# A change to a kernel

A Trainium2 kernel in Tile. Each change is traced through the code before it is run; then its result is given, and at the end why.

## The inputs

From the reference program:

~~~python
D_MODEL = 1024
BATCH = 1
SEQ = 256
DEPTH = 2
CTX_LEN = 256
GRID_W = 64
QBLK = 128
ROPE_BASE = 10000.0
NORM_EPS = 1e-6
NEG_INF = -1e30
SWA_HEADS = 8
SWA_KV_HEADS = 2
SWA_HEAD_DIM = 64
SWA_WINDOW = 128
MLA_HEADS = 8
MLA_Q_RANK = 256
MLA_KV_RANK = 128
MLA_NOPE_DIM = 64
MLA_ROPE_DIM = 32
MLA_V_DIM = 64
DIFF_HEADS = 8
DIFF_HEAD_DIM = 64
DIFF_EPS = 1e-5
N_GROUPS = 4
EXPERTS_PER_GROUP = 8
N_EXPERTS = N_GROUPS * EXPERTS_PER_GROUP
TOP_K = 2
EXPERT_FF = 512
MOE_BLK = 128
AB_IN_WIDTHS = (SWA_HEADS * SWA_HEAD_DIM, SWA_KV_HEADS * SWA_HEAD_DIM, SWA_KV_HEADS * SWA_HEAD_DIM, MLA_Q_RANK, MLA_KV_RANK, MLA_ROPE_DIM)
AB_IN_WIDTH = 512 + 128 + 128 + 256 + 128 + 32
AB_OUT_WIDTH = SWA_HEADS * SWA_HEAD_DIM + MLA_HEADS * MLA_V_DIM
DIFF_IN_WIDTHS = (DIFF_HEADS * 2 * DIFF_HEAD_DIM, DIFF_HEADS * 2 * DIFF_HEAD_DIM, DIFF_HEADS * 2 * DIFF_HEAD_DIM)
DIFF_IN_WIDTH = 3 * DIFF_HEADS * 2 * DIFF_HEAD_DIM
DIFF_OUT_WIDTH = DIFF_HEADS * 2 * DIFF_HEAD_DIM
~~~

The reference program's inputs, by name, type and shape:

~~~text
x: float32 [1, 256, 1024]
c: float32 [1, 1024]
ctx: float32 [1, 256, 1024]
c_ctx: float32 [1024]
norm_mix: float32 [2, 1024]
norm_ffn: float32 [2, 1024]
ada_w: float32 [2, 1024, 6144]
ada_b: float32 [2, 6144]
ab_w_in: float32 [1, 1024, 1184]
mla_q_norm: float32 [1, 256]
mla_w_uq: float32 [1, 256, 768]
mla_kv_norm: float32 [1, 128]
mla_w_ukv: float32 [1, 128, 1024]
swa_sink: float32 [1, 8]
ab_w_out: float32 [1, 1024, 1024]
diff_w_in: float32 [1, 1024, 3072]
diff_lambda_q1: float32 [1, 64]
diff_lambda_k1: float32 [1, 64]
diff_lambda_q2: float32 [1, 64]
diff_lambda_k2: float32 [1, 64]
diff_subln: float32 [1, 128]
diff_w_out: float32 [1, 1024, 1024]
router_group_w: float32 [2, 1024, 4]
router_group_b: float32 [2, 4]
router_expert_w: float32 [2, 1024, 32]
router_expert_b: float32 [2, 32]
expert_w1: float32 [2, 32, 1024, 512]
expert_w3: float32 [2, 32, 1024, 512]
expert_w2: float32 [2, 32, 512, 1024]
final_norm: float32 [1024]
~~~

## The kernel

This version passes the check below. Parts that the changes do not touch are left out, as marked.

~~~python
import math
from contextlib import ExitStack
import numpy as np
import concourse.bass as bass
import concourse.tile as tile
from concourse import mybir
from concourse._compat import with_exitstack
F32 = mybir.dt.float32
F32R = mybir.dt.float32r
BF = mybir.dt.bfloat16
I32 = mybir.dt.int32
AF = mybir.ActivationFunctionType
ALU = mybir.AluOpType
AX = mybir.AxisListType
E = mybir.EngineType
P = 128
D = 1024
KC = 8
SEQ = 256
NTOK = 512
NE = 32
EPS = 1e-6
DEPS = 1e-5
MLA_SCALE = 96.0 ** -0.5
LAMBDA_INIT = 0.8 - 0.6 * math.exp(-0.3)
SM = {}
# ... lines 27 to 32 left out
NSM = _o
CN = {}
# ... lines 35 to 39 left out
NCN = _o
NS = 24
ADL = 3
DWO = (4, 5, 6, 8, 0, 7, 9, 1, 10, 2, 11, 3)
ADO = {0: (0, 1), 1: (2, 3, 4), 2: (5,), 3: (6,), 4: (7,)}
NFIX = (4, 4)
# ... lines 46 to 51 left out
    tiles = []
# ... lines 53 to 59 left out
TILES = [_tiles(4, (128,) + (96,) * 3 + (64,) * 7, "EBACEBCDBCE"), _tiles(4, (96,) + (64,) * 6, "ECEBECECE")]
NTS = [len(ts) for ts in TILES]
COLS = [[rw_ for t in ts for rw_ in t] for ts in TILES]
assert all(all(sum(w for _, w in t) == P for t in ts) for ts in TILES)
assert all(sorted(r for r, _ in c) == list(range(NE)) for c in COLS)
def _segs(tiles):
    res, c = [], 0
    for t in tiles:
        o, s = 0, []
        for _, w in t:
            s.append((c, o, w))
            c, o = c + 1, o + w
        res.append(s)
    return res
SEGS = [_segs(ts) for ts in TILES]
GROUPS = [[[0]] + [list(range(i, min(i + 2, n))) for i in range(1, n, 2)] for n in NTS]
class Buf:
    def __init__(self, tile_, shape, dt):
        self.t = tile_
        n = int(np.prod(shape))
        v = tile_[:, 0:n]
        if dt is not F32:
            v = v.bitcast(dt)
        if len(shape) == 2:
            v = v.rearrange("p (a b) -> p a b", a=shape[0])
        elif len(shape) == 3:
            v = v.rearrange("p (a b c) -> p a b c", a=shape[0], b=shape[1])
        self.v = v
@with_exitstack
def model_kernel(ctx: ExitStack, tc: tile.TileContext, xin, small, cst, ada0, adaw, win, wuq, wukv, wout0, dwin,
                 wout1, ew, out):
    nc = tc.nc
    PE, ACT, DVE, GP, SP = nc.tensor, nc.scalar, nc.vector, nc.gpsimd, nc.sync
    PSUM = bass.MemoryType.PSUM
    cp = ctx.enter_context(tc.tile_pool(name="cp", bufs=1))
    sp = ctx.enter_context(tc.tile_pool(name="sp", bufs=NS))
    up = ctx.enter_context(tc.tile_pool(name="up", bufs=9))
    tp = ctx.enter_context(tc.tile_pool(name="tp", bufs=6))
    psa = ctx.enter_context(tc.tile_pool(name="psa", bufs=4, space=PSUM))
    psb = ctx.enter_context(tc.tile_pool(name="psb", bufs=3, space=PSUM))
    psc = ctx.enter_context(tc.tile_pool(name="psc", bufs=1, space=PSUM))
# ... lines 101 to 104 left out
    def S(shape, dt=F32, kind="data"):
        st_[kind] += 1
        assert st_["data"] + st_["w"] <= NS, st_
        return Buf(sp.tile([P, 2048], F32, tag="s", name="s"), shape, dt)
    def free(n):
        st_["data"] -= n
    def freew(n):
        st_["w"] -= n
        pump()
    def budget(n):
        st_["budget"] = n
        pump()
    def plan(key, src, part=None):
        order[key] = len(stream)
        stream.append((key, src, part))
    def emit():
        key, src, part = stream[st_["next"]]
        assert not limits or st_["next"] < limits[0], key
        st_["next"] += 1
        if part != 1:
            ready[key] = S((2048,), kind="w").t
        b = ready[key]
        src = src() if callable(src) else src
        if part is not None:
            src, b = (x[:, part * 1024:(part + 1) * 1024] for x in (src, b))
        dst = b[:, 0:src.shape[1]] if len(src.shape) == 2 else b.rearrange("p (a n) -> p a n", a=src.shape[1])
        SP.dma_start(out=dst, in_=src)
    def pump():
        end = limits[0] if limits else len(stream)
        while st_["next"] < end:
            least = beyond[1] if beyond and st_["next"] >= beyond[0] else 0
            if stream[st_["next"]][2] != 1 and st_["w"] >= NS - max(st_["budget"], st_["data"], least):
                break
            emit()
    def use(key):
        while st_["next"] <= order[key]:
            emit()
        return ready.pop(key)
    def U(shape=(512,), dt=F32):
        return up.tile([P] + list(shape), dt, tag="u", name="u")
    def T(shape=(8,), dt=F32):
        return tp.tile([P] + list(shape), dt, tag="t", name="t")
    def psA():
        return psa.tile([P, 512], F32, tag="A", name="psA")
    def psB():
        return psb.tile([P, 512], F32, tag="B", name="psB")
    def psC():
        return psc.tile([P, 512], F32, tag="C", name="psC")
    sm = cp.tile([P, NSM - P], F32, name="sm")
    cs = {}
    def smv(n):
        return sm[:, SM[n][0]:SM[n][1]]
    def csv(n):
        return cs[0][:, CN[n][0]:CN[n][1]]
    def plan_moe(l):
        def src(c, i):
            if c < NFIX[l]:
                return ew[l, c, i]
            def f():
                if (l, c) not in eregs:
                    eregs[l, c] = nc.values_load(eid_i[0:1, c:c + 1], engines=[E.SP], min_val=0, max_val=NE - 1)
                return ew[l, bass.ds(eregs[l, c], 1), i].rearrange("a p n -> (a p) n")
            return f
# ... lines 168 to 175 left out
    def plan_ada(l, part, ks=range(KC)):
        for k in ks:
            plan(("ada", l, part, k), adaw[l, k * P:(k + 1) * P, part * 2048:(part + 1) * 2048])
    def plan_mod(md):
        for k in range(4):
            plan(("ada", 1, -md, k), adaw[1, 2 * k * P:2 * (k + 1) * P, md * D:(md + 1) * D]
                 .rearrange("(a p) n -> p a n", p=P))
# ... lines 183 to 215 left out
    for _ in range(6):
        emit()
    identR = cp.tile([P, P], F32R, name="identR")
    ident = identR.bitcast(F32)
    iota1 = smv("iota")
    eid_i = cp.tile([P, NE], I32, name="eid_i")
    cnE = cp.tile([P, 2, NE], F32, name="cnE")
    ones2 = cp.tile([P, 2], F32, name="ones2")
    DVE.memset(ones2, 1.0 / D)
    ones1 = cp.tile([P, 1], F32, name="ones1")
    DVE.memset(ones1, 1.0)
    onesM = ones1.to_broadcast([P, P])
    epst = cp.tile([P, 2], F32, name="epst")
# ... lines 229 to 232 left out
    UB = cp.tile([P, P], BF, name="UB")
    onesB = cp.tile([P, P], BF, name="onesB")
    DVE.memset(onesB, 1.0)
    zerosB = cp.tile([P, 76], BF, name="zerosB")
    DVE.memset(zerosB, 0.0)
    negsink = cp.tile([P, 8], F32, name="negsink")
    desc = cp.tile([P, 8], F32, name="desc")
    DVE.tensor_copy(identR, idt)
    sc2 = T((KC, 2))
    scS = cp.tile([P, KC, 32], F32, name="scS")
    ACT.activation(sc2.rearrange("p k s -> p (k s)"), smv("cT"), AF.Silu)
    DVE.tensor_copy(scS.rearrange("p k (s r) -> p k s r", s=2), sc2[:, :, :, None].to_broadcast([P, KC, 2, 16]))
    modT = cp.tile([P, 2, 6, KC, 2], F32, name="modT")
    Amod = cp.tile([P, 2, 2, KC, 2], F32, name="Amod")
# ... lines 247 to 263 left out
    def ada_a(c):
        w = use(("ada0", c)).rearrange("p (k n) -> p k n", k=KC)
        ps = psC()
        for k in range(KC):
            j = 32 * (k % 4)
            PE.matmul(ps[j:j + 32, 0:256], scS[:, k, :], w[:, k, :], start=(k < 4), stop=(k >= 4))
        freew(1)
        ev = U((256,))
        ACT.copy(ev, ps[:, 0:256])
        return ev
    def ada_b(c, ev):
        ps = psB()
        for m in range(2):
            PE.transpose(ps[:, m * P:(m + 1) * P], ev[:, m * P:(m + 1) * P], ident)
        md = modT[:, 0, 0:2, c, :]
        DVE.tensor_reduce(out=md, in_=ps[:, 0:256].rearrange("p (m j s r) -> p m s j r", m=2, j=4, s=2)[:, :, :, :, 0],
                          axis=AX.X, op=ALU.add)
        DVE.tensor_tensor(md, md, adab[:, 0, 0:2, c:c + 1].to_broadcast([P, 2, 2]), ALU.add)
        DVE.scalar_tensor_tensor(out=Amod[:, 0, 0, c, :], in0=modT[:, 0, 1, c, :], scalar=1.0,
                                 in1=gT[:, 0, c:c + 1].to_broadcast([P, 2]), op0=ALU.add, op1=ALU.mult)
# ... lines 284 to 302 left out
    fillq = [(0, 1, k) for k in range(KC)] + [(0, 2, k) for k in range(KC)] + [(1, 0, k) for k in range(ADL)]
    def fill(n=1):
        for _ in range(n):
            if 1 in ada_ps:
                ada_end()
            if fillq:
                ada_step(*fillq.pop(0))
    def fill_all():
        fill(len(fillq) + 1)
    HALF = (slice(0, SEQ), slice(SEQ, NTOK))
    def split(hi, lo, src, eng=DVE, first=None):
        if first is None:
            ACT.copy(hi, src)
        else:
            first.tensor_copy(hi, src)
        eng.tensor_tensor(lo, src, hi.bitcast(F32), ALU.subtract)
    def mm3(ps, n, lhs, rhs):
        for k in range(n):
            lh, ll = lhs(k)
            rh, rl = rhs(k)
            PE.matmul(ps, lh, rh, start=(k == 0), stop=False)
            PE.matmul(ps, lh, rl, start=False, stop=False)
            PE.matmul(ps, ll, rh, start=False, stop=(k == n - 1))
    class Splits:
        def __init__(self, specs):
            self.specs, self.made, self.i, self.j = specs, [], 0, 0
# ... lines 329 to 350 left out
        def make(self):
            n = self.i
            while self.i == n and n < len(self.specs):
                self.step()
        def get(self, more=True):
            if not self.made:
                self.make()
            r = self.made.pop(0)
            if more:
                self.make()
            return r
    def proj_step(pss, ws2, k, rhs, n):
        for j in range(len(pss)):
            s = slice((j % 2) * P, (j % 2 + 1) * P)
            wh, wl = (x[:, k, s] for x in ws2[j // 2])
            rh, rl = rhs(k)
            o = pss[j][:, 0:n]
            PE.matmul(o, wh, rh, start=(k == 0), stop=False)
            PE.matmul(o, wh, rl, start=False, stop=False)
            PE.matmul(o, wl, rh, start=False, stop=(k == KC - 1))
    xT = [S((4, NTOK)), S((4, NTOK))]
    xmap = {c: xT[c // 4].v[:, c % 4, :] for c in range(KC)}
    def xc(c):
        return xmap[c]
    rstd0 = cp.tile([P, 4], F32, name="rstd0")
# ... lines 376 to 383 left out
    def xtrans(t, h):
        ps = psB()
        for q in range(4):
            PE.transpose(ps[:, q * P:(q + 1) * P], xtok[t // 2].v[:, t % 2, (4 * h + q) * P:(4 * h + q + 1) * P], ident)
        DVE.tensor_copy(xT[h].v[:, :, t * P:(t + 1) * P], ps.rearrange("p (q n) -> p q n", q=4))
# ... lines 389 to 393 left out
    dg = U((4, P))
# ... lines 395 to 400 left out
    free(2)
    def h_mul(l, c, pr):
        xa = U()
        for s in range(2):
            DVE.scalar_tensor_tensor(out=xa[:, HALF[s]], in0=xc(c)[:, HALF[s]], scalar=Amod[:, l, 0, c, s:s + 1],
                                     in1=pr[s], op0=ALU.mult, op1=ALU.mult)
        return xa
    def h_hi(l, c, xa, hi):
        for s in range(2):
            ACT.activation(hi[:, HALF[s]], xa[:, HALF[s]], AF.Identity, bias=modT[:, l, 0, c, s:s + 1])
    def h_lo(l, c, xa, hi, lo, gp=False):
        for s in range(2):
            hs, b = HALF[s], modT[:, l, 0, c, s:s + 1]
            if s and gp:
                GP.tensor_scalar(xa[:, hs], xa[:, hs], b, None, op0=ALU.add)
                GP.tensor_tensor(lo[:, hs], xa[:, hs], hi[:, hs].bitcast(F32), ALU.subtract)
            else:
                DVE.scalar_tensor_tensor(out=lo[:, hs], in0=xa[:, hs], scalar=b, in1=hi[:, hs].bitcast(F32),
                                         op0=ALU.add, op1=ALU.subtract)
# ... lines 420 to 429 left out
    def kr_step(c, pk):
        for j in range(4):
            PE.matmul(pk[32 * j:32 * j + 32, :], krw[:, c + j, :], xas.pop(c + j), start=(c == 0), stop=(c == 4))
# ... lines 433 to 462 left out
    DVE.tensor_copy(UB, csv("U"))
    def rope_lat(ps, dst, p0, cosn, sinn):
        t = U((SEQ,))
        r = U((SEQ,))
        DVE.tensor_tensor(t[p0:P], ps[p0:P, 0:SEQ], csv(cosn)[p0:P], ALU.mult)
        for q in range(p0 // 32, 4):
            a, b = slice(32 * q, 32 * q + 32), slice(32 * (q ^ 1), 32 * (q ^ 1) + 32)
            DVE.tensor_tensor(r[b], ps[a, 0:SEQ], csv(sinn)[a], ALU.mult)
        DVE.tensor_tensor(dst[p0:P, 0:SEQ], t[p0:P], r[p0:P], ALU.add)
    Y = S((4, NTOK))
    def proj(ws, j):
        ps = psB()
        s = slice(j * P, (j + 1) * P)
        mm3(ps, KC, lambda k: (ws[0][:, k, s], ws[1][:, k, s]), hc3)
        return ps
# ... lines 478 to 486 left out
    X = S((4, NTOK), F32R)
    Z = S((4, NTOK), F32R)
# ... lines 489 to 491 left out
    def latent_sums(n, qs):
        if not pqs:
            pqs.append(psA())
        for t in range(4):
            for i, q in enumerate(qs):
                PE.matmul(pqs[0][:, n + 2 * t:n + 2 * t + 2], q[:, t * P:(t + 1) * P], ones2, start=(i == 0),
                          stop=(i == len(qs) - 1))
    def latent_stats():
        pq = pqs[0]
        rqv = T((2, 4))
        for n, m in ((0, D / 256), (1, D / 128)):
            ACT.activation(rqv[:, n, :], pq[:, 8 * n:8 * n + 8].rearrange("p (t r) -> p t r", r=2)[:, :, 0], AF.Sqrt,
                           bias=epst[:, 0:1], scale=m)
        ACT.activation(T((1,)), epst[:, 0:1], AF.Exp)
        DVE.reciprocal(rqv, rqv)
        for n in range(2):
            dgs.append(U((4, P)))
            DVE.tensor_tensor(dgs[n], ident[:, None, :].to_broadcast([P, 4, P]),
                              rqv[:, n, :, None].to_broadcast([P, 4, P]), ALU.mult)
    def latents():
        pr = [psA(), psA()]
        for n in range(2):
            PE.matmul(pr[n], onesM, dgs[n].rearrange("p t n -> p (t n)"), start=True, stop=True)
        for j in range(2):
            DVE.scalar_tensor_tensor(out=Y.v[:, j, :], in0=Y.v[:, j, :], scalar=smv("qn")[:, j:j + 1], in1=pr[0],
                                     op0=ALU.mult, op1=ALU.mult)
            split(X.v[:, j, :], X.v[:, 2 + j, :], Y.v[:, j, :])
        DVE.scalar_tensor_tensor(out=Y.v[:, 2, :], in0=Y.v[:, 2, :], scalar=smv("kvn"), in1=pr[1], op0=ALU.mult,
                                 op1=ALU.mult)
        split(kvn3[0], kvn3[1], Y.v[:, 2, :])
    krb, krs = T((2,)), U()
    def kr_shift():
        pb = psB()
        for c in range(KC):
            j = 32 * (c % 4)
            PE.matmul(pb[j:j + 32, 0:2], krw[:, c, :], modT[:, 0, 0, c, :], start=(c < 4), stop=(c >= 4))
        DVE.tensor_copy(krb, pb[:, 0:2])
        for s in range(2):
            ACT.activation(krs[:, HALF[s]], pk[:, HALF[s]], AF.Identity, bias=krb[:, s:s + 1])
    def rope32(ps, ps2, dst):
        ACT.copy(dst[:, SEQ:], ps[:, SEQ:])
        t = U((2, SEQ))
        DVE.tensor_tensor(t[:, 0, :], ps[:, 0:SEQ], csv("cosB"), ALU.mult)
        DVE.tensor_tensor(t[:, 1, :], ps2[:, 0:SEQ], csv("sinB"), ALU.mult)
        DVE.tensor_tensor(dst[:, 0:SEQ], t[:, 0, :], t[:, 1, :], ALU.add)
    def kr_sum():
        ps, ps2 = psB(), psA()
        PE.matmul(ps, csv("sel"), krs, start=True, stop=True)
        PE.matmul(ps2[:, 0:SEQ], csv("sel2"), krs[:, 0:SEQ], start=True, stop=True)
        rope32(ps, ps2, Y.v[:, 3, :])
    kvn3 = [Z.v[:, n, :] for n in (0, 3)]
    lates, nlate = [], [0]
    def late(*a):
        lates.append(a)
        if len(lates) > 1:
            nlate[0] += 1
            split(*lates.pop(0), DVE if nlate[0] in (99,) else GP)
# ... lines 549 to 641 left out
    def unit_pv(u, PT):
# ... lines 643 to 660 left out
        DVE.tensor_tensor(lo[:, w], ps[:, 0:nq * P], hi[:, w].bitcast(F32), ALU.subtract)
    def run_units(units, scores, maxs, exps, scale, transpose, pv, fills, hook, prime=0, ex=None):
        n = len(units)
        mx, pts, PT = {}, {}, {}
# ... lines 665 to 735 left out
    def av_turn():
        ps = psB()
        for t in range(4):
            PE.transpose(ps[:, t * P:(t + 1) * P], avt[:, t * P:(t + 1) * P], ident)
        ACT.copy(Y.v[:, 0, :], ps)
    ex0 = {}
    def first(i):
        u = units[i]
        ex0[i] = unit_exp(u, *unit_max(u, unit_scores(u)))
    def hl_out(ps, hi, lo):
        ACT.copy(hi, ps)
        DVE.tensor_tensor(lo, ps, hi.bitcast(F32), ALU.subtract)
    def up_q(ps, blk, n):
        s = slice(blk * P, (blk + 1) * P)
        mm3(ps[:, 0:n], 2, lambda k: (wq[0][:, k, s], wq[1][:, k, s]),
            lambda k: (X.v[:, k, 0:n], X.v[:, 2 + k, 0:n]))
# ... lines 752 to 780 left out
    def early0(i):
        if i == 7:
            oT.append([S((KC, SEQ), F32R) for _ in range(2)])
        if i == 13:
            free(5)
            budget(17)
        if i in (15, 17, 19, 21):
            Wo.step(GP)
# ... lines 789 to 792 left out
    def stat_acc(acc, c, s):
        if c == 0:
            ACT.activation(acc, xc(c)[:, HALF[s]], AF.Square)
        else:
            sq = U((SEQ,))
            ACT.activation(sq, xc(c)[:, HALF[s]], AF.Square)
            DVE.tensor_tensor(acc, acc, sq, ALU.add)
    def rstd_tok(sq, bank=None):
        ps = (bank or psB)()
        PE.matmul(ps[:, 0:4], onesB, zerosB[:, 0:4], start=True, stop=False)
        for i, q in enumerate(sq):
            for t in range(2):
                PE.matmul(ps[:, 2 * t:2 * t + 2], q[:, t * P:(t + 1) * P], ones2, start=False,
                          stop=(i == len(sq) - 1 and t == 1))
        sd = T((4,))
        ACT.activation(sd[:, 0:2], ps[:, 0:4].rearrange("p (t r) -> p t r", r=2)[:, :, 0], AF.Sqrt,
                       bias=epst[:, 0:1])
        DVE.reciprocal(sd[:, 2:4], sd[:, 0:2])
        return sd[:, 2:4]
    def rstd_diag(rs):
        dg = U((2, P))
        for t in range(2):
            ACT.activation(dg[:, t, :], ident, AF.Copy, scale=rs[:, t:t + 1])
        return dg
    def rstd_spread(dg):
        ps = psB()
        for t in range(2):
            PE.matmul(ps[:, t * P:(t + 1) * P], onesM, dg[:, t, :], start=True, stop=True)
        return ps[:, 0:SEQ]
    def out_block(l, ws, c, s, oc, dst=None):
        ps = psA()
        n = slice((c % 2) * P, (c % 2 + 1) * P)
        mm3(ps[:, 0:SEQ], KC, lambda k: (ws[0][:, k, n], ws[1][:, k, n]), lambda k: oc(k, s))
        DVE.scalar_tensor_tensor(out=xc(c)[:, HALF[s]] if dst is None else dst, in0=ps[:, 0:SEQ],
                                 scalar=modT[:, l, 2, c, s:s + 1], in1=xc(c)[:, HALF[s]], op0=ALU.mult, op1=ALU.add)
    rw = smv("rw").rearrange("p (l k n) -> p l k n", l=2, k=KC)
    rb = smv("rb").rearrange("p (l n) -> p l n", l=2)
    PG = cp.tile([P, 4, 2 * NE], F32, name="PG")
    posm = cp.tile([P, 4, NE], F32, name="posm")
    Ghl = cp.tile([P, 4, NE, 2], F32R, name="Ghl")
    cnts = cp.tile([P, NE], F32, name="cnts")
    ev = cp.tile([P, 5, NE], F32, name="ev")
    ab = cp.tile([P, 4, NE], BF, name="ab")
    it = cp.tile([P, 4], F32, name="it")
    ii = cp.tile([P, 2], I32, name="ii")
    TT, RD = DVE.tensor_tensor, DVE.tensor_reduce
    d4 = desc[:, None, 0:4].to_broadcast([P, 2, 4])
    hi_t, lo_t = {}, {}
    rbias = cp.tile([P, 2, 36], F32, name="rbias")
    class Half:
        def __init__(self, l, s, ps, last=True):
            self.l, self.s, self.ps, self.last = l, s, None, last
            self.bank = ps
            self.rwa = U((KC, 36))
            rwb = U((KC, 36))
            TT(self.rwa, rw[:, l, :, :], Amod[:, l, 1, :, s:s + 1].to_broadcast([P, KC, 36]), ALU.mult)
            TT(rwb, rw[:, l, :, :], modT[:, l, 3, :, s:s + 1].to_broadcast([P, KC, 36]), ALU.mult)
            self.rwb = rwb
            self.sq = []
            self.xt, self.brow, self.xas = [], [], {}
        def squares(self, c):
            sq = U((SEQ,))
            ACT.activation(sq, xc(c)[:, HALF[self.s]], AF.Square)
            if c % 2 == 0:
                xa = U((2, SEQ))
                self.xas[c], self.xas[c + 1] = xa[:, 0, :], xa[:, 1, :]
            ACT.activation(self.xas[c], xc(c)[:, HALF[self.s]], AF.Copy,
                           scale=Amod[:, self.l, 1, c, self.s:self.s + 1])
            if 0 < c < 7:
                GP.tensor_tensor(self.sq[0], self.sq[0], sq, ALU.add)
            else:
                self.sq.append(sq)
        def products(self, c):
# ... lines 866 to 873 left out
            if c == 0:
                PE.matmul(ps[:, 0:76], onesB, zerosB, start=True, stop=False)
            if c in (2, 3):
                pb = psB()
                for q in range(4):
                    k = 4 * (c - 2) + q
                    PE.transpose(pb[:, q * P:(q + 1) * P],
                                 modT[:, self.l, 3, k, self.s:self.s + 1].to_broadcast([P, P]), ident)
                self.brow.append(U())
                ACT.copy(self.brow[-1], pb)
            if c == KC - 1:
                self.sums(0, 1)
            for t in range(2):
                PE.matmul(ps[:, 36 * t:36 * t + 36], xc(c)[:, HALF[self.s]][:, t * P:(t + 1) * P], self.rwa[:, c, :],
                          start=False, stop=False)
            if c == KC - 1:
                self.sums(1, 2)
            if c in (4, KC - 1):
                k0 = 0 if c == 4 else 4
                self.xt += [psB(), psB() if c == 4 else psA()]
                for t in range(2):
                    for q in range(4):
                        PE.matmul(self.xt[k0 // 2 + t][:, q * P:(q + 1) * P], self.xas[k0 + q][:, t * P:(t + 1) * P],
                                  ident, start=(q == 0 or not self.last), stop=not self.last, is_transpose=True)
        def sums(self, a, b):
            for i in range(a, b):
                for t in range(2):
                    PE.matmul(self.ps[:, 72 + 2 * t:74 + 2 * t], self.sq[i][:, t * P:(t + 1) * P], ones2,
                              start=False, stop=(i == 1 and t == 1))
    def ffn_in(h, torder):
        l, s, ps = h.l, h.s, h.ps
        t0 = 2 * s
        sd = T((4,))
        ACT.activation(sd[:, 0:2], ps[:, 72:76].rearrange("p (t r) -> p t r", r=2)[:, :, 0], AF.Sqrt,
                       bias=epst[:, 0:1])
        DVE.reciprocal(sd[:, 2:4], sd[:, 0:2])
        rs = sd[:, 2:4]
        rt = U((2, 256))
        lg = rt[:, :, 200:236]
        for t in range(2):
            DVE.scalar_tensor_tensor(out=lg[:, t, :], in0=ps[:, 36 * t:36 * t + 36], scalar=rs[:, t:t + 1],
                                     in1=rbias[:, s, :], op0=ALU.mult, op1=ALU.add)
        hi_t[s], lo_t[s] = S((2, D), F32R), S((2, D), F32R)
        cols = (slice(0, 512), slice(512, D))
        hs = {}
        def h_hi(t, q):
            ACT.copy(hi_t[s].v[:, t, cols[q]], hs[t, q])
        def h_lo(t, q, eng):
            eng.tensor_tensor(lo_t[s].v[:, t, cols[q]], hs[t, q], hi_t[s].v[:, t, cols[q]].bitcast(F32), ALU.subtract)
        last = t0 + 1 == torder[-1]
        def ps_lo(t, q):
            DVE.scalar_tensor_tensor(out=lo_t[s].v[:, t, cols[q]], in0=h.xt[2 * q + t], scalar=rs[:, t:t + 1],
                                     in1=hi_t[s].v[:, t, cols[q]].bitcast(F32), op0=ALU.mult, op1=ALU.subtract)
        if last:
            dg = U((2, P))
            for t in range(2):
                ACT.activation(dg[:, t, :], ident, AF.Copy, scale=sd[:, t:t + 1])
            for q in (1, 0):
                for t in range(2):
                    PE.matmul(h.xt[2 * q + t], dg[:, t, :], h.brow[q], start=False, stop=True)
            for q in (1, 0):
                for t in range(2):
                    ACT.activation(hi_t[s].v[:, t, cols[q]], h.xt[2 * q + t], AF.Copy, scale=rs[:, t:t + 1])
        else:
            for t in range(2):
                hs[t, 1] = U()
                ACT.activation(hs[t, 1], h.xt[2 + t], AF.Copy, scale=rs[:, t:t + 1])
                GP.tensor_tensor(hs[t, 1], hs[t, 1], h.brow[1], ALU.add)
            for t in range(2):
                h_hi(t, 1)
                h_lo(t, 1, GP)
        yield
        R = lambda a, n: rt[:, :, a:a + n]
        G = lambda a: rt[:, :, a:a + 32].rearrange("p t (g e) -> p t g e", g=4)
        g = lg[:, :, 0:4]
        e4 = lg[:, :, 4:36].rearrange("p t (g e) -> p t g e", g=4)
        gmax, t1, ps_, gs, gt1, gt2, pm1, pm2 = (R(n, 1) for n in range(8))
        ohg, eqg, m4, t4 = R(12, 4), R(16, 4), R(20, 4), R(24, 4)
        tq, oh1, oh2, px, pe = (G(n) for n in (28, 60, 92, 124, 160))
        gx = R(156, 4)
        b4 = lambda a: a.to_broadcast([P, 2, 4])
        b8 = lambda a: a[:, :, :, None].to_broadcast([P, 2, 4, 8])
        d84 = desc[:, None, None, :].to_broadcast([P, 2, 4, 8])
        RD(out=m4, in_=e4, axis=AX.X, op=ALU.max)
        RD(out=gmax, in_=g, axis=AX.X, op=ALU.max)
        TT(tq, e4, b8(m4), ALU.is_equal)
        TT(eqg, g, b4(gmax), ALU.is_equal)
        TT(tq, tq, d84, ALU.mult)
        TT(eqg, eqg, d4, ALU.mult)
        RD(out=t4, in_=tq, axis=AX.X, op=ALU.max)
# ... lines 964 to 975 left out
        TT(ab[:, t0:t0 + 2, :].rearrange("p t (g e) -> p t g e", g=4), oh1, oh2, ALU.add)
        if last:
            ps_lo(0, 1)
        for t in range(0 if last else 2):
            hs[t, 0] = U()
            DVE.scalar_tensor_tensor(out=hs[t, 0], in0=h.xt[t], scalar=rs[:, t:t + 1], in1=h.brow[0], op0=ALU.mult,
                                     op1=ALU.add)
            h_hi(t, 0)
            h_lo(t, 0, DVE)
        yield
        pp = (psA if last else psB)()[:, 0:128].rearrange("p (t n) -> p t n", t=4)
        for t in range(2):
            before = torder[:torder.index(t0 + t)]
            for i, b in enumerate(before):
                PE.matmul(pp[:, t, :], onesB, ab[:, b, :], start=(i == 0), stop=False)
            PE.matmul(pp[:, t, :], UB, ab[:, t0 + t, :], start=not before, stop=True)
        if last:
            for i, b in enumerate(torder):
                PE.matmul(pp[:, 2, :], onesB, ab[:, b, :], start=(i == 0), stop=(i == len(torder) - 1))
        DVE.scalar_tensor_tensor(out=PG[:, t0:t0 + 2, 0:NE], in0=pp[:, 0:2, :], scalar=1.0, in1=ab[:, t0:t0 + 2, :],
                                 op0=ALU.add, op1=ALU.mult)
        if last:
            DVE.tensor_copy(cnts, pp[:, 2, :])
        if t0 == torder[0]:
            ohS[0] = S((2, 1024), F32R)
        group_oh(l, 0, len(torder), PG, slice(t0, t0 + 2))
        if last:
            for t, q in ((0, 0), (1, 0), (1, 1)):
                ps_lo(t, q)
# ... lines 1005 to 1018 left out
        for pm, gt in ((pm1, gt1), (pm2, gt2)):
            TT(gt, gs, pm, ALU.mult)
            TT(gt, gt, ps_, ALU.mult)
        b32 = lambda a: a.to_broadcast([P, 2, 32])
        TT(R(60, 32), R(60, 32), b32(gt1), ALU.mult)
        TT(R(92, 32), R(92, 32), b32(gt2), ALU.mult)
        TT(PG[:, t0:t0 + 2, NE:], R(60, 32), R(92, 32), ALU.add)
    byl = lambda n, l: smv(n).rearrange("p (l c) -> p l c", l=2)[:, l, :]
    def rank(l):
# ... lines 1028 to 1032 left out
        DVE.scalar_tensor_tensor(out=key, in0=cnts[0:64], scalar=32.0, in1=byl("tie", l)[0:64], op0=ALU.mult, op1=ALU.add)
        TT(tmp, key, ident[0:64, 0:NE], ALU.mult)
        TT(tm2, key, ident[0:64, NE:64], ALU.mult)
        TT(tmp, tmp, tm2, ALU.add)
        RD(out=kc, in_=tmp, axis=AX.X, op=ALU.add)
# ... lines 1038 to 1046 left out
    def rank_ids():
        ps = psB()
        for i, v in enumerate((smv("pidx")[0:32], perm_[1][0:32])):
            PE.matmul(ps[:, i * NE:(i + 1) * NE], v.to_broadcast([32, P]), perm_[0][0:32, 0:NE], start=True, stop=True)
        DVE.tensor_copy(eid_i[0:1], ps[0:1, 0:NE])
        DVE.tensor_copy(cnE, ps[:, 0:2 * NE].rearrange("p (a n) -> p a n", a=2))
        limits.pop(0)
        pump()
    def permute_t(T_):
        ps = psB()
        for t in range(T_):
            PE.transpose(ps[0:64, t * P:(t + 1) * P], PG[:, t, :], ident)
        pt = U()
        ACT.copy(pt[0:64, 0:T_ * P], ps[0:64, 0:T_ * P])
        return pt
    def permute(T_, pt):
        ps = psB()
        for t in range(T_):
            PE.matmul(ps[:, t * 64:(t + 1) * 64], pt[0:64, t * P:(t + 1) * P], perm_[0][0:64, :], start=True,
                      stop=True)
        v = ps[:, 0:T_ * 64].rearrange("p (t n) -> p t n", t=T_)
        DVE.tensor_copy(posm[:, 0:T_, :], v[:, :, 0:NE])
        DVE.tensor_copy(Ghl[:, 0:T_, :, 0], v[:, :, NE:])
        TT(Ghl[:, 0:T_, :, 1], v[:, :, NE:], Ghl[:, 0:T_, :, 0].bitcast(F32), ALU.subtract)
    nb, cum, sel, w1_, w2_ = (ev[:, n, :] for n in range(5))
    def block_of(l):
        c0, ex, bs = (it[:, n:n + 1] for n in range(3))
        DVE.tensor_scalar(w1_, cum, -1.0, c0, op0=ALU.mult, op1=ALU.add)
        TT(w2_, w1_, nb, ALU.is_lt)
        DVE.scalar_tensor_tensor(out=sel, in0=w1_, scalar=0.0, in1=w2_, op0=ALU.is_ge, op1=ALU.mult)
        TT(w2_, sel, cnE[:, 0, :], ALU.mult)
        RD(out=ex, in_=w2_, axis=AX.X, op=ALU.add)
        DVE.tensor_copy(ii[:, 1:2], ex)
        DVE.scalar_tensor_tensor(out=w1_, in0=w1_, scalar=64.0, in1=byl("cap", l), op0=ALU.mult, op1=ALU.add)
        TT(w2_, sel, w1_, ALU.mult)
        RD(out=bs, in_=w2_, axis=AX.X, op=ALU.add)
        DVE.tensor_scalar(c0, c0, 1.0, None, op0=ALU.add)
# ... lines 1084 to 1097 left out
    def oh_of(g, T_):
        return ohS[0].v[:, g % 2, 0:T_ * 256].rearrange("p (t n) -> p t n", t=T_)
    def group_oh(l, g, T_, pos, ts=slice(0, 4)):
# ... lines 1101 to 1103 left out
        for i, n in enumerate(GROUPS[l][g]):
            segs = SEGS[l][n]
            while segs:
                c, o, w = segs[0]
                k = len([1 for x in segs if x[2] == w])
                dst = oh[:, :, i * P + o:i * P + o + k * w].rearrange("p t (a s) -> p t a s", a=k)
                TT(dst, iota1[:, None, None, 0:w].to_broadcast([P, n_t, k, w]),
                   pos[:, :, c:c + k][:, :, :, None].to_broadcast([P, n_t, k, w]), ALU.is_equal)
                segs = segs[k:]
    hi_c = lambda t, c: hi_t[t // 2].v[:, t % 2, c]
    lo_c = lambda t, c: lo_t[t // 2].v[:, t % 2, c]
    def gather0(T_, ts, pss, done=0):
        oh = oh_of(0, T_)
        for n, a in enumerate((hi_c, lo_c)):
            for hf in range(2):
                for i, t in enumerate(ts, done + n * len(ts)):
                    PE.matmul(pss[hf], oh[:, t, 0:P], a(t, slice(hf * 512, (hf + 1) * 512)), start=(i == 0),
                              stop=(i == 2 * T_ - 1))
    def moe(l, T_, gens, pre=None, hook=None, begin=None, end=None):
        nt = T_ * P
        nh = nt // SEQ
        cs_ = lambda c: slice(c * P, (c + 1) * P)
        def group_gather(g):
            xg = S((KC, 256))
            oh = oh_of(g, T_)
            n = P * len(GROUPS[l][g])
            if n == P:
                xts = []
                pss = pre if g == 0 and pre else [psA(), psA()]
                if g == 0:
                    gather0(T_, (0, 1), pss, 4 if pre else 0)
                for hf in range(2):
                    ps = pss[hf]
                    if g:
                        for t in range(T_):
                            for a, src in enumerate((hi_c, lo_c)):
                                PE.matmul(ps, oh[:, t, 0:n], src(t, slice(hf * 512, (hf + 1) * 512)),
                                          start=(t == 0 and a == 0), stop=(t == T_ - 1 and a == 1))
                    xts.append(U())
                    ACT.copy(xts[hf], ps)
                for hf in range(2):
                    ps = psB()
                    for q in range(4):
                        PE.transpose(ps[:, cs_(q)], xts[hf][:, cs_(q)], ident)
                    ACT.copy(xg.v[:, 4 * hf:4 * hf + 4, 0:n], ps.rearrange("p (c n) -> p c n", c=4))
                return xg
            for c0 in range(0, KC, 2):
                ps = psB()
                for i in range(2):
                    for t in range(T_):
                        for a, src in enumerate((hi_c, lo_c)):
                            PE.matmul(ps[:, i * n:(i + 1) * n], src(t, cs_(c0 + i)), oh[:, t, 0:n],
                                      start=(t == 0 and a == 0), stop=(t == T_ - 1 and a == 1))
                ACT.copy(xg.v[:, c0:c0 + 2, 0:n], ps[:, 0:2 * n].rearrange("p (c n) -> p c n", c=2))
            return xg
        def loader(e, wts):
            def f(m, hf):
                key = ("ew", l, e, 2 * m + hf)
                if key not in wts:
                    wts[key] = use(key)
                return wts[key].rearrange("p (k n) -> p k n", k=4)
            return f
        def ffn1(ps, parts, m, xg, ns, mid=None):
            for hf in range(2):
                for k in range(4):
                    for sl, wt in parts:
                        PE.matmul(ps[sl, :], xg(hf * 4 + k, sl), wt(m, hf)[:, k, :], start=(hf == 0 and k == 0),
                                  stop=(hf == 1 and k == 3))
                freew(ns)
                if mid and hf == 0:
                    mid()
        def hmid_of(hm, p1, p3, sl=None):
            sl = U() if sl is None else sl
            n = p1.shape[-1]
            ACT.activation(sl[:, 0:n], p1, AF.Silu)
            DVE.tensor_tensor(hm, sl[:, 0:n], p3, ALU.mult)
        def slots_t(oh, oht=None):
            ps = psB()
            for t in range(T_):
                PE.transpose(ps[:, t * P:(t + 1) * P].bitcast(F32R), oh[:, t, :], identR)
            oht = U((512,), F32R) if oht is None else oht
            ACT.copy(oht[:, 0:nt], ps[:, 0:nt])
            return oht
        def hmid_t(hm, ht=None):
            ps = psB()
            for q in range(4):
                PE.transpose(ps[:, q * P:(q + 1) * P], hm[:, q * P:(q + 1) * P], ident)
            ht = U() if ht is None else ht
            ACT.copy(ht, ps)
            return ht.rearrange("p (q s) -> p q s", q=4)
        def ffn2(ps, parts, hf, ht):
            for k in range(4):
                for sl, wt in parts:
                    PE.matmul(ps[sl, :], ht[:, k, sl], wt(2, hf)[:, k, :], start=(k == 0), stop=(k == 3))
        def y_split(ps, gsl, ysp=None):
            yh, yl = ysp or (U((512,), F32R), U((512,), F32R))
            ACT.activation(yh, ps, AF.Copy, scale=gsl)
            DVE.scalar_tensor_tensor(out=yl, in0=ps, scalar=gsl, in1=yh.bitcast(F32), op0=ALU.mult, op1=ALU.subtract)
            return yh, yl
        def add_to_x(c, ps):
            for s in range(nh):
                DVE.scalar_tensor_tensor(out=xc(c)[:, HALF[s]], in0=ps[:, HALF[s]], scalar=modT[:, l, 5, c, s:s + 1],
                                         in1=xc(c)[:, HALF[s]], op0=ALU.mult, op1=ALU.add)
        def combine(hf, ysp, oht, qs=range(4)):
            for q in qs:
                ps = psB()
                for a in range(2):
                    PE.matmul(ps[:, 0:nt], ysp[a][:, cs_(q)], oht[:, 0:nt], start=(a == 0), stop=(a == 1))
                add_to_x(hf * 4 + q, ps)
        def rest():
# ... lines 1214 to 1217 left out
            rf = S((4, 512)).v
            tmp, xt, xg, hb = (rf[:, n, :] for n in range(4))
            wt = lambda m, hf: wb[hf].t.rearrange("p (k n) -> p k n", k=4)
            hm, ht = hb[:, 0:256], hb[:, 256:512]
            with tc.If(nblk > 0):
                with tc.For_i(0, nblk, 1):
                    er = nc.values_load(ii[0:1, 1:2], engines=[E.SP], min_val=0, max_val=NE - 1)
                    def load(m):
                        for i in range(2):
                            SP.dma_start(out=wb[i].t,
                                         in_=ew[l, bass.ds(er, 1), 2 * m + i].rearrange("a p n -> (a p) n"))
                    load(0)
                    selb = sel[:, None, :].to_broadcast([P, T_, NE])
                    big = tmp[:, 0:4 * NE].rearrange("p (t e) -> p t e", t=4)
                    pb = T((4,))
# ... lines 1233 to 1235 left out
                    TT(oh.rearrange("p t (d s) -> p t d s", d=2),
                       iota1[:, None, None, 0:64].to_broadcast([P, T_, 2, 64]),
                       pb[:, 0:T_, None, None].to_broadcast([P, T_, 2, 64]), ALU.is_equal)
                    gg = T((4, 2), F32R)
                    for a in range(2):
# ... lines 1241 to 1300 left out
        NT = NTS[l]
        for p in range(NT):
# ... lines 1303 to 1320 left out
            for m in range(2):
                pm.append(psA())
                ffn1(pm[m], parts, m, xgc, len(segs), rank_ids if p == m == 0 else None)
                if m == 0:
# ... lines 1325 to 1359 left out
            for hf in range(2):
                if p == NT - 1 and hf:
                    end(0, lambda: combine(0, ys[0], oht))
                py = psA()
                ffn2(py, parts, hf, ht)
                freew(len(segs))
# ... lines 1366 to 1377 left out
    wss = []
    def out_half(l, s, h, oc, gen=None):
        for c in range(KC):
            if c % 2 == 0 and len(wss) <= c // 2:
                wss.append(Wo.get())
            out_block(l, wss[c // 2], c, s, oc)
            h.squares(c)
            if not gen and c == 2:
                ACT.activation(T((1,)), epst[:, 0:1], AF.Sqrt)
            if gen and c in (0, 1, 2, 5):
                next(gen, None)
            if c:
                h.products(c - 1)
            if c % 2 and gen:
                free(2)
                budget((12,11,9,8)[c // 2])
        h.products(KC - 1)
    half = Half(0, 1, psA, False)
    out_half(0, 1, half, och)
    gen = ffn_in(half, [2, 3, 0, 1])
    free(2)
    budget(14)
    half = Half(0, 0, psA)
    out_half(0, 0, half, och, gen)
    free(2)
    budget(8)
    last = ffn_in(half, [2, 3, 0, 1])
    next(last)
    pre = [psA(), psA()]
    gather0(4, (2, 3), pre)
    for _ in range(2):
        next(last)
    fillq.extend([(1, 0, k) for k in range(ADL, KC)])
    fill(3)
    next(last)
    fill(KC - ADL - 3)
    W1 = Splits([(("dwin", j), KC, 2) for j in DWO])
    sqs = [[], []]
    def squares(c):
        for s in range(2):
            sq = U((SEQ,))
            ACT.activation(sq, xc(c)[:, HALF[s]], AF.Square)
            if 0 < c < 5:
                GP.tensor_tensor(sqs[s][0], sqs[s][0], sq, ALU.add)
            elif c > 5:
                DVE.tensor_tensor(sqs[s][1], sqs[s][1], sq, ALU.add)
            else:
                sqs[s].append(sq)
    def end0(hf, add):
        if hf == 0:
            ACT.activation(T((1,)), epst[:, 0:1], AF.Sqrt)
        add()
        for c in range(4 * hf, 4 * hf + 4):
            squares(c)
    moe(0, 4, (last, gen), pre, fill_all, None, end0)
    fillq.extend([(1, 1, k) for k in range(KC)] + [(1, -4, k) for k in range(4)])
    cs[0] = U()
    SP.dma_start(out=cs[0], in_=cst[:, 0:512])
    fill(2)
    lamt = T((4,))
    lp = T((2,))
    lv = smv("lam").rearrange("p (a b) -> p a b", a=2)
    DVE.tensor_tensor(lp, lv[:, :, 0], lv[:, :, 1], ALU.mult)
    nlam = cp.tile([P, 1], F32, name="nlam")
    sl1 = cp.tile([P, 1], F32, name="sl1")
    DVE.tensor_scalar(sl1, smv("subln"), 1.0 - LAMBDA_INIT, None, op0=ALU.mult)
# ... lines 1444 to 1446 left out
    W1.step(DVE, DVE)
    rss = [rstd_tok(a, psA) for a in sqs]
    dgs = [rstd_diag(r) for r in rss]
    fill(1)
    prs = [rstd_spread(dg) for dg in dgs]
    for c in range(KC):
        xa = h_mul(1, c, prs)
# ... lines 1454 to 1458 left out
        xb = xa
    h_lo(1, KC - 1, xb, *h13(KC - 1), True)
    fill(2)
    ps = psB()
    PE.matmul(ps[:, 0:2], onesM, lp, start=True, stop=True)
    ACT.activation(lamt[:, 0:2], ps[:, 0:2], AF.Exp)
    DVE.tensor_tensor(lamt[:, 2:3], lamt[:, 1:2], lamt[:, 0:1], ALU.subtract)
    DVE.tensor_scalar(nlam, lamt[:, 2:3], -LAMBDA_INIT, None, op0=ALU.add)
    k1 = [[S((4, NTOK), F32R) for _ in range(2)] for _ in range(2)]
    def k_out(j, ps):
        dst = U()
        ACT.copy(dst[:, SEQ:], ps[:, SEQ:])
        rope_lat(ps, dst, 0, "cosA", "sinA")
        split(*(x[j // 4].v[:, j % 4, :] for x in k1), dst, GP)
    def k_tile(j2):
        ws = W1.get()
        for j in range(2):
            ps = psB()
            s = slice(j * P, (j + 1) * P)
            mm3(ps, KC, lambda k: (ws[0][:, k, s], ws[1][:, k, s]), h13)
            k_out(2 * j2 + j, ps)
        free(2)
    def q_tile(j2):
        ws = W1.get()
        for j in range(2):
            ps = psB()
            s = slice(j * P, (j + 1) * P)
            mm3(ps[:, 0:SEQ], KC, lambda k: (ws[0][:, k, s], ws[1][:, k, s]),
                lambda k: tuple(x[:, 0:SEQ] for x in h13(k)))
            dst = U((SEQ,))
            rope_lat(ps, dst, 0, "cosA", "sinA")
            split(*(x.v[:, 2 * j2 + j, :] for x in q1), dst, GP)
        free(2)
    def v_tile(j):
        ws = W1.get()
        for t2 in range(2):
            ps = psB()
            for t in range(2):
                ts_ = slice((2 * t2 + t) * P, (2 * t2 + t + 1) * P)
                mm3(ps[:, t * 256:(t + 1) * 256], KC, lambda k: tuple(x[:, ts_] for x in h13(k)),
                    lambda k: (ws[0][:, k, :], ws[1][:, k, :]))
            ACT.copy(v1[j // 2].v[:, 2 * t2:2 * t2 + 2, (j % 2) * 256:(j % 2 + 1) * 256],
                     ps.rearrange("p (t n) -> p t n", t=2))
        free(2)
    wl = [W1.get(False)]
    pss = [psA() for _ in range(2)]
    for k in range(KC):
        proj_step(pss, wl, k, h13, NTOK)
# ... lines 1507 to 1518 left out
    def d_scores(u):
        h, qt = u
        ps = [psA(), psA()]
        for a, b in ((0, 0), (0, 1), (1, 0)):
            for i in range(2):
                pr = slice(64 * i, 64 * i + 64)
                PE.matmul(ps[i], q1[a].v[pr, h, qt * P:(qt + 1) * P], k1[b][h // 4].v[pr, h % 4, :],
                          start=(a + b == 0), stop=(a == 1))
        return ps
    def d_max(u, ps):
        st = T((8,))
        for i in range(2):
            DVE.tensor_reduce(out=st[:, i:i + 1], in_=ps[i], axis=AX.X, op=ALU.max)
        DVE.tensor_scalar(st[:, 2:4], st[:, 0:2], -0.125, None, op0=ALU.mult)
        return ps, st
    def d_exp(u, ps, st):
        res = []
        for i in range(2):
            pt = U()
            ACT.activation(pt, ps[i], AF.Exp, bias=st[:, 2 + i:3 + i], scale=0.125, accum_out=st[:, 4 + i:5 + i])
            res.append(pt)
        return res, st
    def d_scale(u, res):
        pts, st = res
        DVE.reciprocal(st[:, 6:8], st[:, 4:6])
        DVE.scalar_tensor_tensor(out=st[:, 7:8], in0=st[:, 7:8], scalar=st[:, 4:5], in1=nlam, op0=ALU.mult,
                                 op1=ALU.mult)
        DVE.scalar_tensor_tensor(out=pts[0], in0=pts[1], scalar=st[:, 7:8], in1=pts[0], op0=ALU.mult, op1=ALU.add)
        return pts[0], st[:, 6:7]
    def d_transpose(u, pts):
        pt, rec = pts
        ps = psB()
        for b in range(4):
            PE.transpose(ps[:, b * P:(b + 1) * P], pt[:, b * P:(b + 1) * P], ident)
        o = U()
        ACT.copy(o, ps)
        return o, rec
    ssD = cp.tile([P, 2, 16], F32, name="ssD")
    def d_pv(u, PTs):
        h, qt = u
        PT, rec = PTs
        ps = psB()
        for b in range(4):
            PE.matmul(ps[:, 0:P], PT[:, b * P:(b + 1) * P], v1[h // 4].v[:, b, (h % 4) * P:(h % 4 + 1) * P],
                      start=(b == 0), stop=(b == 3))
        sq = U((P,))
        ACT.activation(sq, ps[:, 0:P], AF.Square, scale=rec, accum_out=ssD[:, 0, 2 * h + qt:2 * h + qt + 1])
        DVE.tensor_scalar(oD.v[:, 2 * h + qt, :], ps[:, 0:P], rec, None, op0=ALU.mult)
    Wo = Splits([(("wout1", j), KC, 2) for j in range(4)])
    oDs = []
    def d_rstd(a, b):
        ACT.activation(ssD[:, 1, a:b], ssD[:, 0, a:b], AF.Sqrt, bias=epst[:, 1:2], scale=1.0 / P)
        DVE.reciprocal(ssD[:, 1, a:b], ssD[:, 1, a:b])
    def d_norm(hp):
        v = oD.v[:, 4 * hp:4 * hp + 4, :]
        TT(v, v, ssD[:, 1, 4 * hp:4 * hp + 4][:, :, None].to_broadcast([P, 4, P]), ALU.mult)
    def d_turn(hp):
        ps = psB()
        for i in range(4):
            PE.transpose(ps[:, i * P:(i + 1) * P], oD.v[:, 4 * hp + i, :], ident)
        hi, lo = (x.v[:, 2 * hp:2 * hp + 2, :].rearrange("p a b -> p (a b)") for x in oDs)
        ACT.activation(hi, ps, AF.Copy, scale=sl1)
        DVE.scalar_tensor_tensor(out=lo, in0=ps, scalar=sl1, in1=hi.bitcast(F32), op0=ALU.mult, op1=ALU.subtract)
    def early1(i):
# ... lines 1583 to 1589 left out
        if i == 14:
            oDs.extend(S((KC, SEQ), F32R) for _ in range(2))
            d_rstd(0, 12)
        if i == 15:
# ... lines 1594 to 1597 left out
            d_norm(2)
            d_turn(1)
    run_units([(h, qt) for h in range(8) for qt in range(2)], d_scores, d_max, d_exp, d_scale, d_transpose, d_pv,
              lambda i: i in (1, 2, 3, 14, 15), early1, 3)
    d_rstd(12, 16)
    d_norm(3)
    d_turn(2)
    fill_all()
    free(5)
    budget(9)
    d_turn(3)
    free(1)
    x1 = S((KC, SEQ))
    half = Half(1, 0, psC)
    for c in range(KC):
        if c % 2 == 0:
            ws = Wo.get(False)
        out_block(1, ws, c, 0, lambda k, s: tuple(x.v[:, k, :] for x in oDs), x1.v[:, c, :])
        xmap[c] = x1.v[:, c, :]
        half.squares(c)
        if c:
            half.products(c - 1)
        if c % 2:
            free(2)
            Wo.make()
    half.products(KC - 1)
    free(4)
    budget(5)
    last = ffn_in(half, [0, 1])
    fillq.extend([(1, -5, k) for k in range(4)])
    for n in (0, 0, 4, 0):
        next(last)
        fill(n)
    fin = {}
    def begin1():
        fin["g"], fin["o"] = S((KC, P)), S((2, D))
        GP.tensor_tensor(fin["g"].v, ident[:, None, :].to_broadcast([P, KC, P]),
                         gT[:, 4, :, None].to_broadcast([P, KC, P]), ALU.mult)
    def end1(hf, add):
        if hf == 0:
            ACT.activation(T((1,)), epst[:, 0:1], AF.Sqrt)
            fin["ps"] = psC()
            PE.matmul(fin["ps"][:, 0:4], onesB, zerosB[:, 0:4], start=True, stop=False)
        add()
        fin[hf] = [psA(), psA()]
        for c in range(4 * hf, 4 * hf + 4):
            sq = U((SEQ,))
            ACT.activation(sq, xc(c)[:, 0:SEQ], AF.Square)
            for t in range(2):
                PE.matmul(fin[hf][t][:, (c % 4) * P:(c % 4 + 1) * P], xc(c)[:, t * P:(t + 1) * P], fin["g"].v[:, c, :],
                          start=True, stop=True)
            for t in range(2):
                PE.matmul(fin["ps"][:, 2 * t:2 * t + 2], sq[:, t * P:(t + 1) * P], ones2, start=False,
                          stop=(c == KC - 1 and t == 1))
    moe(1, 2, (last,), None, fill_all, begin1, end1)
    sd = T((4,))
    ACT.activation(sd[:, 0:2], fin["ps"][:, 0:4].rearrange("p (t r) -> p t r", r=2)[:, :, 0], AF.Sqrt,
                   bias=epst[:, 0:1])
    DVE.reciprocal(sd[:, 2:4], sd[:, 0:2])
    for hf in range(2):
        cols = slice(hf * 512, (hf + 1) * 512)
        for t in range(2):
            o = fin["o"].v[:, t, cols]
            if t:
                ACT.activation(o, fin[hf][t], AF.Copy, scale=sd[:, 2 + t:3 + t])
            else:
                DVE.tensor_scalar(o, fin[hf][t], sd[:, 2 + t:3 + t], None, op0=ALU.mult)
            SP.dma_start(out=out[t * P:(t + 1) * P, cols], in_=o)
def _rope_tables(n, dim):
    rows = n // 64
    row = np.repeat(np.arange(rows, dtype=np.float32), 64)
    col = np.tile(np.arange(64, dtype=np.float32), rows)
    nf = dim // 4
    inv = (np.float32(10000.0) ** (-np.arange(nf, dtype=np.float32) / np.float32(nf))).astype(np.float32)
    ang = np.concatenate([row[:, None] * inv, col[:, None] * inv], axis=-1).astype(np.float32)
    return np.cos(ang).astype(np.float32), np.sin(ang).astype(np.float32)
def _constants():
    cst = np.zeros((P, NCN), np.float32)
    def put(n, a):
        cst[:, CN[n][0]:CN[n][1]] = a
# ... lines 1678 to 1690 left out
def _layout(a):
# ... lines 1692 to 1695 left out
    def put(n, v):
        sm[:, SM[n][0]:SM[n][1]] = np.asarray(v).reshape(P, -1) if np.asarray(v).shape[0] == P else v
# ... lines 1698 to 1713 left out
    put("lam", lam)
    put("ident", np.eye(P, dtype=f))
    put("rkc", np.broadcast_to(np.array([[r for r, _ in c] for c in COLS], f).reshape(1, -1), (P, 64)))
    put("cap", np.broadcast_to(np.array([[w for _, w in c] for c in COLS], f).reshape(1, -1), (P, 64)))
# ... lines 1718 to 1721 left out
    put("tiec", np.tile(tie.T, (4, 1)))
    put("pidx", np.tile(np.arange(NE, dtype=f), 4).reshape(P, 1))
# ... lines 1724 to 1728 left out
    def kmaj(w):
        return w.reshape(-1, P, w.shape[1]).transpose(1, 0, 2).reshape(P, -1)
# ... lines 1731 to 1760 left out
_NAMES = ("xin", "small", "cst", "ada0", "adaw", "win", "wuq", "wukv", "wout0", "dwin", "wout1", "ew")
def kernel(**inputs):
    import concourse.bacc as bacc
    from concourse.bass_utils import run_bass_kernel_spmd
    arrays = _layout({k: np.asarray(v) for k, v in inputs.items()})
    nc = bacc.Bacc("TRN2", target_bir_lowering=False, num_devices=1, dynamic_dma_scratch_size=1024)
    args = [nc.dram_tensor(f"in_{n}_dram", arrays[n].shape, F32, kind="ExternalInput").ap() for n in _NAMES]
    o = nc.dram_tensor("out_0_dram", (SEQ, D), F32, kind="ExternalOutput").ap()
    with tile.TileContext(nc) as tc:
        model_kernel(tc, *args, o)
    r = run_bass_kernel_spmd(nc, [{f"in_{n}_dram": arrays[n] for n in _NAMES}], core_ids=[0])
    return r.results[0]["out_0_dram"].reshape(1, SEQ, D)
~~~

## The check

Each version is built for the chip and then run in the instruction-level simulator with its race detector on. The run must end, and the outputs must be finite and agree with the reference within bounds. A version can fail by a data race, a semaphore race, a deadlock, NaN or inf, wrong values, a read of memory that it has not written, or a refusal by the build. The simulator fills memory that was never written with NaN and refuses most reads of bytes that still belong to an earlier tile. Tile gives a tile its slot at its first write; tiles of one tag take their slots in the order in which the code first writes them, while other ready work may be reordered; a deadlock over slots is found when the kernel is built.

## Change 1, to the kernel above

~~~diff
--- before.py
+++ after.py
@@ -925,12 +925,15 @@
             DVE.scalar_tensor_tensor(out=lo_t[s].v[:, t, cols[q]], in0=h.xt[2 * q + t], scalar=rs[:, t:t + 1],
                                      in1=hi_t[s].v[:, t, cols[q]].bitcast(F32), op0=ALU.mult, op1=ALU.subtract)
         if last:
-            dg = U((2, P))
+            pr = psA()
             for t in range(2):
-                ACT.activation(dg[:, t, :], ident, AF.Copy, scale=sd[:, t:t + 1])
+                PE.matmul(pr[:, t * P:(t + 1) * P], sd[:, t:t + 1].to_broadcast([P, P]), ident, start=True, stop=True)
+            sdr = U((SEQ,))
+            ACT.activation(sdr, pr[:, 0:SEQ], AF.Copy, scale=1.0 / 32)
             for q in (1, 0):
                 for t in range(2):
-                    PE.matmul(h.xt[2 * q + t], dg[:, t, :], h.brow[q], start=False, stop=True)
+                    r = slice(64 * q + 32 * t, 64 * q + 32 * t + 32)
+                    PE.matmul(h.xt[2 * q + t], sdr[r, t * P:(t + 1) * P], h.brow[q][r], start=False, stop=True)
             for q in (1, 0):
                 for t in range(2):
                     ACT.activation(hi_t[s].v[:, t, cols[q]], h.xt[2 * q + t], AF.Copy, scale=rs[:, t:t + 1])
@@ -1132,6 +1135,7 @@
                 pss = pre if g == 0 and pre else [psA(), psA()]
                 if g == 0:
                     gather0(T_, (0, 1), pss, 4 if pre else 0)
+                    fill(2 if pre else 1)
                 for hf in range(2):
                     ps = pss[hf]
                     if g:
@@ -1405,12 +1409,10 @@
     next(last)
     pre = [psA(), psA()]
     gather0(4, (2, 3), pre)
-    for _ in range(2):
+    fillq.extend([(1, 0, k) for k in range(ADL, KC)])
+    for n in (0, 0, KC - ADL - 2):
         next(last)
-    fillq.extend([(1, 0, k) for k in range(ADL, KC)])
-    fill(3)
-    next(last)
-    fill(KC - ADL - 3)
+        fill(n)
     W1 = Splits([(("dwin", j), KC, 2) for j in DWO])
     sqs = [[], []]
     def squares(c):
@@ -1625,7 +1627,7 @@
     budget(5)
     last = ffn_in(half, [0, 1])
     fillq.extend([(1, -5, k) for k in range(4)])
-    for n in (0, 0, 4, 0):
+    for n in (0, 2, 0, 1):
         next(last)
         fill(n)
     fin = {}
~~~

### Trace

1. The hunks, in order.
 - `ffn_in`, `last` branch: `dg` (tag "u", [P,2,128]) and two ACT scalings give way to `pr = psA()` (tag "A", 4 banks), two PE matmuls, `sdr = U((SEQ,))` and one ACT copy scaled by 1/32. The four matmuls into `h.xt[2q+t]` now contract 32 partitions, `r = slice(64*q+32*t, ...)`.
 - `group_gather`: `fill(2 if pre else 1)` after `gather0`, for g = 0.
 - Layer 0 driver: three `next(last)` followed by fills 0, 0, 3.
 - Layer 1 driver: fills (0,2,0,1) replace (0,0,4,0).

2. Is the arithmetic the same? `PE.matmul(pr[:, t*P:(t+1)*P], sd[:, t:t+1].to_broadcast([P, P]), ident, ...)` has lhsT[k,m] = sd[k,t], so out[m,n] = sum_k sd[k,t]·I[k,n] = sd[n,t] on every row m. `sdr` holds sd[n,t]/32 on 128 rows.
 The update is sum over 32 rows of sdr[row, tP+m]·brow[q][row, n]. `brow` comes from transposing `modT[...].to_broadcast([P, P])`, so every row of it holds the same 512 values. The sum is 32·(sd[m]/32)·brow[n] = sd[m]·brow[n], what the diagonal matrix produced. Division by 32 is exact, so this closes on the numbers.

3. Who writes sd before the read? `ACT.activation(sd[:, 0:2], ps[:, 72:76]...)` writes columns 0 and 1; the new lines read column t in (0,1). Both `pr` halves, 256 columns, are written before `pr[:, 0:SEQ]` is read. `sdr[r, t*P:(t+1)*P]` lies inside [128,256], and `h.brow[q][r]` is [32,512]. No byte is unwritten.

4. Are the operands legal? (q,t) = (1,0), (1,1), (0,0), (0,1) give starts 64, 96, 0, 32. The Trainium skill (TensorE, packing small matmuls) allows row tiles at 0/32/64/96, with operands starting there; `sdr` and `brow` share each start. All are F32. A broadcast stationary operand already stands in `onesM` and in `v.to_broadcast([32, P])`. Output is [128,512] F32, one bank. Each `pr` half is 128 columns of one bank; the second half's `start=True` clears bits but not data, and nothing later accumulates there.

5. Can different row tiles collide in a bank? The skill's PSUM page warns that different row tiles must not write one bank at the same time. Here the four row tiles go to four different tiles: `self.xt += [psB(), psB() if c == 4 else psA()]` gives xt = [B,B,B,A], four live banks.
 What of the earlier write to each bank, the 128-row transposes `start=(q == 0 or not self.last)`? The new matmuls need `sdr`, which waits for ACT, which waits for the `pr` matmuls, which need `sd` and so the statistics read of `h.ps`. The final `sums(1, 2)` precede the last transposes in issue, so the `sd` dependency alone does not cover those; but the `pr` matmuls are issued after them on PE, and the TensorE page states that MATMULs complete in program order. Any such transpose issued earlier has ended before `sdr` exists. The data dependency on `h.xt` keeps the scheduler from swapping the pair. Closed.

6. Does accumulation still add? The transposes are fp32, and the PSUM page says an fp32 transpose sets the bits. The new matmuls have `start=False`, so they add over 128 output partitions. K does not alter which bits are used. The existing transposes and their flags are untouched.

7. Do four A slots suffice? Layer 0: `h.ps` is A, `xt[3]` is A, then `pr` is A. Printed reads of `h.ps` (sd and lg) precede the `pr` writes in code. After `sdr`, `pr` is dead. Then `pre` takes two, and `pp` is `psA if last`. Live at `pp`: xt[3], pre0, pre1, pp = 4. `pr`'s release needs only the ACT copy, which waits on none of the later A tiles. No cycle.
 Layer 1: `Half(1, 0, psC)` keeps h.ps out of A; live are xt[3] and pr, then pp. B is full with xt[0..2], and that is why `pr` has to be A. Closed.

8. The "u" pool: `sdr` stands where `dg` stood in first-write order after `rt`, with the same 1 KiB payload. One tile is swapped for one, and its last reader is the last of the four matmuls.

9. Are the generators advanced alike? Layer 0: one earlier `next` plus three is four; before, 1+2+1 = 4. Layer 1: four and four. No default argument is passed to these, but the count is unchanged.

10. Are all ada steps taken? Layer 0 queue: ADL=3 to KC=8 is five items; three in the driver, then `fill(2)` in `group_gather` because `pre` is set. Layer 1 queue: four items; 2 + 1, then `fill(1)`. In both, `ada_end` for the last part falls to the next `fill`, and `fill_all` passes `len(fillq) + 1`, so it ends the last part even with an empty queue. `if fillq:` makes any surplus call harmless. GROUPS[l][0] = [0], so n == P and the branch runs once per layer. `ada_step` and `ada_end` are left out.

11. Does the earlier layer 1 fill clash with `h.ps` in psC? Fills now begin after the second `next`; the printed reads of `h.ps` all precede the first yield. If `ada_step` takes the single C bank, its release is ahead. Parts of `ffn_in` are left out.

12. Does the delayed `freew` break `assert st_["data"] + st_["w"] <= NS`? `xg = S((KC, 256))` is now counted before the last ada weights are freed. `pump` stops at w >= 24 − max(budget, data, least). With `budget(8)`, w is at most 16 by pump; layer 0 data is xT 2, hi/lo 4, oh 1, xg 1 = 8, total 24. With `budget(5)`, w is at most 19; x1, hi, lo, oh and xg are 5, total 24. Both hold exactly.
 `begin1` then takes two more in layer 1. One ada weight would matter only if `begin` runs before `group_gather(0)`; that call site and the value of `beyond` are left out, so this remains a residual risk.

13. Can the fill inside `group_gather` deadlock over "s"? New weight DMAs from `pump` are first written before xg's ACT copy. They wait on a slot freed by ada matmuls on PE, issued after `gather0`; those matmuls need only weights planned before. The transposes and xg's copy follow in code. No loop is visible.

14. Weighing: no fault follows from the printed lines. The riskiest new access is the 32-row accumulation into `h.xt`; it closes on `slice(64 * q + 32 * t, ...)` giving each bank its own row tile, and on the `pr` to `sdr` chain. The remaining doubt is weight-slot accounting around the unseen `begin` call. The forecast is a pass.

Verdict before the run: it passes the check (chance of passing: 77 in 100).

### Result

The version passed the check. It also gave the right result on a Trainium2 chip.

## Why change 1 passed

A near version deadlocked:

~~~text
DeadlockException: Deadlock detected!
Tile psB_3140 (needed by I-3141, InstMatmult from kernel.py::930) is waiting for a slot of tag 'B' of pool 'psb' (bufs=3); all of that tag's slots are held by psB_3036, psB_3037, psB_3122.
If the tiles on a line above must be live at the same time, raise bufs= for their tag or give some of them another tag.
  line 1771, in kernel: with tile.TileContext(nc) as tc:
~~~

From that version to this one:

~~~diff
--- before.py
+++ after.py
@@ -926,5 +926,5 @@
                                      in1=hi_t[s].v[:, t, cols[q]].bitcast(F32), op0=ALU.mult, op1=ALU.subtract)
         if last:
-            pr = psB()
+            pr = psA()
             for t in range(2):
                 PE.matmul(pr[:, t * P:(t + 1) * P], sd[:, t:t + 1].to_broadcast([P, P]), ident, start=True, stop=True)
~~~

The change could most easily have broken at the bank for `pr`, which spreads `sd` over the rows. `self.xt += [psB(), psB() if c == 4 else psA()]` runs for c = 4 and c = 7, so `h.xt` is [B, B, B, A] and all three slots of tag 'B' are taken. These tiles are read by the `hi_t` lines and last by `ps_lo`, which wait for the matmuls with `sdr`; `sdr` is copied from `pr`.

With `pr = psB()` the build reports `psB_3140`, needed by a matmul, waiting while `psB_3036`, `psB_3037` and `psB_3122` hold the slots. These are likely `xt[0]`, `xt[1]` and `xt[2]`: the first two numbers are adjacent, as the pair at c = 4 would be. Their release needs `pr`, and `pr` needs their release.

`pr = psA()` breaks the cycle. Tag 'A' has four slots; before `pre` is taken, layer 0 holds at most `h.ps`, `xt[3]` and `pr` there. `pr` is freed after one ACT copy that waits on no later A tile. When `pp` comes, `xt[3]`, two of `pre` and `pp` make four. The rule, that a tile cannot take a slot whose holders wait for it, comes from the message and the code.

The trace in hindsight. The forecast was right. Step 7 decided it: "B is full with xt[0..2], and that is why `pr` has to be A", which the near run confirms. The recounts hold: five and four ada items, four `next` calls per generator, a 1 KiB `sdr`. Steps 10, 11 and 13 lean on `ada_step` and `ada_end`, which are left out. Step 5's "are issued after them on PE" presumes that the scheduler kept code order. Step 12's totals of 24 rest partly on unseen allocations and frees; its doubt about `begin` and step 13's about weight slots are settled by the pass. The right result on the chip shows no harm from the row tiles of steps 4 and 5 in that run.

To carry over. When a change adds a PSUM tile between the writing and the last read of other tiles, count the live tiles of its tag at its first write; if they fill every slot, check that at least one of them can be released without waiting for the new tile. Here `xt[3]` waits for `pr` too, but tag 'A' has slots to spare.
